# A change to a kernel

A Trainium2 kernel in Tile. Each change is traced through the code before it is run; then its result is given, and at the end why.

## The inputs

From the reference program:

~~~python
D_MODEL = 1024
BATCH = 1
SEQ = 128
DEPTH = 2
DEC_BATCH = 1
DEC_SEQ = 1024
PAST_LEN = 128
GRID_W = 64
N_EVEN = (DEPTH + 1) // 2
N_ODD = DEPTH // 2
EPS = 1e-6
H_A = 4
DH_A = D_MODEL // 8
W_A = H_A * DH_A
CHUNK_A = 128
FORGET_BIAS = 3.0
HQ_B = 8
HKV_B = 2
G_B = HQ_B // HKV_B
DH_B = D_MODEL // 16
W_B = HQ_B * DH_B
QBLOCK = 128
ROPE_THETA = 10000.0
H_C = 16
DH_C = D_MODEL // 16
W_C = H_C * DH_C
WIN_R_MAX = 8
WIN_C = 16
EVEN_SIZES = (W_A, W_A, W_A, W_A, 4 * H_A, W_B, HKV_B * DH_B, HKV_B * DH_B, W_A + W_B)
IN_EVEN = 4 * W_A + 4 * H_A + W_B + 2 * HKV_B * DH_B + W_A + W_B
IN_ODD = 4 * W_C
kernel_name = 'hybrid_mlstm_gqa_natten_diffusion_step'
_drawn_inputs = setup_inputs
def setup_inputs(seed: int = 0) -> dict:
    key = jax.random.key(seed)
    ks = jax.random.split(key, 32)
    nrm = lambda k, shape, s=1.0: s * jax.random.normal(k, shape, jnp.float32)
    gate_offset = jnp.tile(jnp.repeat(jnp.array([0.0, FORGET_BIAS], jnp.float32), H_A), 2)
    return {
        'x_prompt': nrm(ks[0], (BATCH, SEQ, D_MODEL)),
        'x_sample': nrm(ks[1], (DEC_BATCH, DEC_SEQ, D_MODEL)),
        'state_mlstm_C': nrm(ks[2], (DEC_BATCH, N_EVEN, 2, H_A, DH_A, DH_A), 0.1),
        'state_mlstm_n': nrm(ks[3], (DEC_BATCH, N_EVEN, 2, H_A, DH_A), 0.1),
        'state_mlstm_m': nrm(ks[4], (DEC_BATCH, N_EVEN, 2, H_A)),
        'cache_gqa_k': nrm(ks[5], (DEC_BATCH, N_EVEN, HKV_B, PAST_LEN, DH_B)),
        'cache_gqa_v': nrm(ks[6], (DEC_BATCH, N_EVEN, HKV_B, PAST_LEN, DH_B)),
        'cache_na_k': nrm(ks[7], (DEC_BATCH, N_ODD, H_C, PAST_LEN, DH_C)),
        'cache_na_v': nrm(ks[8], (DEC_BATCH, N_ODD, H_C, PAST_LEN, DH_C)),
        'c': nrm(ks[9], (DEC_BATCH, D_MODEL)),
        'c_ctx': nrm(ks[10], (D_MODEL,)),
        'w_mod': nrm(ks[11], (DEPTH, D_MODEL, 3 * D_MODEL), 0.5 * D_MODEL ** -0.5),
        'b_mod': nrm(ks[12], (DEPTH, 3 * D_MODEL), 0.01),
        'g_pre': 1.0 + nrm(ks[13], (DEPTH, D_MODEL), 0.05),
        'g_post': 1.0 + nrm(ks[14], (DEPTH, D_MODEL), 0.05),
        'w_in_ab': nrm(ks[15], (N_EVEN, D_MODEL, IN_EVEN), D_MODEL ** -0.5),
        'b_gates_ab': gate_offset + nrm(ks[16], (N_EVEN, 4 * H_A), 0.1),
        'g_hnorm_a': 1.0 + nrm(ks[17], (N_EVEN, W_A), 0.05),
        'g_qnorm_b': 1.0 + nrm(ks[18], (N_EVEN, DH_B), 0.05),
        'g_knorm_b': 1.0 + nrm(ks[19], (N_EVEN, DH_B), 0.05),
        'w_out_ab': nrm(ks[20], (N_EVEN, W_A + W_B, D_MODEL), (W_A + W_B) ** -0.5),
        'w_in_c': nrm(ks[21], (N_ODD, D_MODEL, IN_ODD), D_MODEL ** -0.5),
        'rpb_c': nrm(ks[22], (N_ODD, H_C, 2 * WIN_R_MAX - 1, 2 * WIN_C - 1), 0.1),
        'w_out_c': nrm(ks[23], (N_ODD, W_C, D_MODEL), W_C ** -0.5),
    }
def setup_inputs(seed=0):
    import zlib
    import numpy as np
    out = dict(_drawn_inputs(seed))
    spreads = {}
    factors = {'state_mlstm_C': 5.92,
     'state_mlstm_n': 21.922,
     'state_mlstm_m': 6.874,
     'cache_gqa_k': 8.0,
     'cache_gqa_v': 6.962,
     'g_post': 2.746,
     'g_hnorm_a': 4.561,
     'g_qnorm_b': 8.0,
     'rpb_c': 4.813}
    for name, (base, spread) in spreads.items():
        noise = np.random.default_rng([zlib.crc32(name.encode()), seed]).standard_normal(out[name].shape)
        drawn = base * np.exp(spread * noise) if base else spread * noise
        out[name] = __import__('jax').numpy.asarray(drawn.astype(out[name].dtype))
    for name, factor in factors.items():
        out[name] = (out[name] * factor).astype(out[name].dtype)
    return out
~~~

## The kernel

This version passes the check below. Parts that the changes do not touch are left out, as marked.

~~~python
import itertools
from contextlib import ExitStack, contextmanager
import numpy as np
import concourse.bass as bass
import concourse.tile as tile
from concourse import mybir
from concourse._compat import with_exitstack
F32 = mybir.dt.float32
F32R = mybir.dt.float32r
AF = mybir.ActivationFunctionType
ALU = mybir.AluOpType
AX = mybir.AxisListType
PSUM = bass.MemoryType.PSUM
DRAM = bass.MemoryType.DRAM
P = 128
D = 1024
KB = D // P
T = 1152
NT = 9
NC = 3
CW = 384
HA = 4
DHB = 64
EPS = 1e-6
NEG = -1e30
NSLOT = 34
BANKS = {"pj": 2, "s": 3, "tr": 1, "ptr": 1, "o": 1}
TOKG = ((2576, 256, "kv"), (2064, 256, "q0"), (2320, 256, "q1"))
def chunk_order(d):
    return list(range(8)) if d == 0 else list(range(7, -1, -1))
class Kern:
    def __init__(self, ctx, tc, a, dbg):
        self.tc, self.nc, self.a, self.dbg = tc, tc.nc, a, dbg
        mk = lambda n, **k: ctx.enter_context(tc.tile_pool(name=n, bufs=1, **k))
        self.cp = mk("const")
        self.up = mk("slots")
        self.wp = mk("stage")
        self.sp = mk("small")
        self.dp = mk("scratch", space=DRAM)
        self.pp = mk("psum", space=PSUM)
        self.uid = 0
        self.flip = 0
        self.turn = self.turn5 = 0
    @contextmanager
    def phase(self, n, *tags):
        with self.tc.tile_pool(name=self.name(n), bufs=1, reuse_waits="tile") as tp:
            self.tp = tp
            for t in tags:
                self.t(*t)
            yield
    def name(self, n):
        self.uid += 1
        return f"{n}_{self.uid}"
    def u(self, shape, dt=F32, n="u"):
        return self.up.tile(shape, dt, tag="u", bufs=NSLOT, name=self.name(n))
    def ytile(self):
        return self.up.tile([P, T], F32, tag="y", bufs=1, name=self.name("y"))
    def st(self, shape, dt=F32, n="st"):
        return self.wp.tile(shape, dt, tag="st", bufs=3, name=self.name(n))
    def t(self, tag, bufs, shape, dt=F32):
        return self.tp.tile(shape, dt, tag=tag, bufs=bufs, name=self.name(tag))
    def sm(self, w, n="sm"):
        return self.sp.tile([P, w], F32, tag=f"sm{(w + 15) // 16}", bufs=16, name=self.name(n))
    def smg(self, w):
        return self.sp.tile([P, 4], F32, tag="smg", bufs=16, name=self.name("smg"))[:, :w]
    def ring(self, n, bufs):
        ts = [self.u([P, 2, 512], n=n) for _ in range(bufs // 2)]
        turn = itertools.cycle([t[:, i] for t in ts for i in range(2)])
        return lambda: next(turn)
    def const(self, shape, n, dt=F32):
        return self.cp.tile(shape, dt, tag=n, name=n)
    def ps(self, tag, dt=F32):
        return self.pp.tile([P, 512], dt, tag=tag, bufs=BANKS[tag], name=self.name(tag))
    def evac(self, out, in_):
        self.flip ^= 1
        if self.flip:
            self.nc.scalar.copy(out, in_)
        else:
            self.nc.vector.tensor_copy(out, in_)
    def flipped(self, out, in_):
        self.nc.tensor.transpose(out, in_, self.ident)
    def split(self, hi, lo, src, eng_hi=None, eng_lo=None):
        nc = self.nc
        if eng_hi is nc.vector:
            nc.vector.tensor_copy(hi, src)
        else:
            nc.scalar.copy(hi, src)
        (eng_lo or nc.gpsimd).tensor_tensor(lo, src, hi.bitcast(F32), ALU.subtract)
    def raw(self):
        return self.wp.tile([P, D], F32, tag="raw", bufs=2, name=self.name("raw"))
    def weights(self, src, vec="", raw=None):
        nc = self.nc
        if raw is None:
            raw = self.raw()
            nc.sync.dma_start(raw, src)
        hi = self.u([P, D], F32R, "whi")
        lo = self.u([P, D], F32R, "wlo")
        self.split(hi, lo, raw, eng_hi=nc.vector if vec == "hi" else None, eng_lo=nc.vector if vec == "lo" else None)
        return hi, lo
    def rstd(self, out, ss, n):
        nc = self.nc
        w = ss.shape[-1]
        nc.gpsimd.tensor_scalar(out, ss, 1.0 / n, EPS, ALU.mult, ALU.add)
        nc.gpsimd.tensor_tensor(out, out, self.mhalf[:, :w], ALU.pow)
    def setup(self):
# ... lines 106 to 117 left out
        pt = self.ps("tr")
        nc.tensor.transpose(pt[:, :100], rows, self.ident[:100, :100])
        self.par = self.const([P, 100], "par")
        nc.vector.tensor_copy(self.par, pt[:, :100])
        th = self.sm(16)
        nc.scalar.activation(th, self.par[:, 0:16], AF.Tanh, scale=0.5)
        sl = self.sm(16)
        nc.vector.scalar_tensor_tensor(sl, th, 1.0, self.par[:, 0:16], ALU.add, ALU.mult)
        self.cT = self.const([P, KB, 32], "cT")
        nc.vector.memset(self.cT, 0.0)
        for r in range(2):
            nc.vector.tensor_scalar(self.cT[:, :, r], sl[:, r * KB : (r + 1) * KB], 0.5, None, ALU.mult)
        self.shift, self.scale = {}, {}
        self.csd = self.dp.tile([2 * KB, P], F32, name="csd")
        nc.vector.tensor_scalar(sl, sl, 0.5, None, ALU.mult)
        pt = self.ps("tr")
        nc.tensor.transpose(pt[: 2 * KB, :P], sl, self.ident)
        cr = self.st([2 * KB, P], n="cr")
        nc.vector.tensor_copy(cr, pt[: 2 * KB, :P])
        nc.sync.dma_start(self.csd, cr)
        self.x1d = self.dp.tile([T, D], F32, name="x1d")
        self.ggd = self.dp.tile([2, KB, 2, P], F32, name="ggd")
        self.rbd = self.dp.tile([2, NT, 8, P], F32, name="rbd")
        self.yd = self.dp.tile([8, P, T], F32, name="yd")
        self.gzd = self.dp.tile([4, P, T], F32, name="gzd")
    def mod_load(self, g):
        ws = []
        for q in range(4):
            wm = self.u([P, 2, 512], n="wm")
            self.nc.sync.dma_start(wm.rearrange("p a b -> p (a b)"), self.a["w_mod"][g, :, q * D : (q + 1) * D])
            ws.append(wm)
        return ws
    def mod_group(self, ws):
        nc = self.nc
        pm = self.ps("pj")
        for q, wm in enumerate(ws):
            for kk in range(2):
                k = 2 * q + kk
                b = 32 * (k % 4)
                nc.tensor.matmul(pm[b : b + 32, :], self.cT[:, k, :], wm[:, kk, :], start=k < 4, stop=k >= 4, tile_position=(0, b))
        acc = self.st([P, 512], n="acc")
        self.evac(acc, pm)
        return acc
    def mod_first(self, kind, g, ws):
        nc = self.nc
        m = (self.shift, self.scale)[kind][0]
        acc = self.mod_group(ws)
        p2 = self.ps("tr")
        for j in range(4):
            nc.tensor.matmul(p2[:, 2 * j : 2 * j + 2], acc[:, j * P : (j + 1) * P], self.sel, start=True, stop=True)
        nc.vector.tensor_copy(m[:, 4 * g : 4 * g + 4, :], p2[:, 0:8].rearrange("p (b r) -> p b r", r=2))
        self.mod_end(m, 0, kind, 4 * g, 4 * g + 4)
    def mod_end(self, m, l, kind, lo=0, hi=KB):
        nc = self.nc
        col = lambda c: self.par[:, c + lo : c + hi, None].to_broadcast([P, hi - lo, 2])
        m = m[:, lo:hi]
        nc.vector.tensor_tensor(m, m, col(16 + 24 * l + 8 * kind), ALU.add)
        if kind == 1:
            nc.vector.scalar_tensor_tensor(m, m, 1.0, col(64 + 8 * l), ALU.add, ALU.mult)
        if kind == 2:
            nc.vector.tensor_tensor(m, m, col(84 + 8 * l), ALU.mult)
            pt = self.ps("ptr")
            nc.tensor.transpose(pt[:16, :P], m.rearrange("p k r -> p (k r)"), self.ident)
            rows = self.st([16, P], n="gr")
            nc.vector.tensor_copy(rows, pt[:16, :P])
            nc.sync.dma_start(self.ggd[l].rearrange("k r p -> (k r) p"), rows)
    def mods_rest(self):
        nc, a = self.nc, self.a
        mp = self.const([P, 2, 4, KB, 2], "mp")
        junk = self.t("mj", 1, [P, 512])
        for hf in range(2):
            cb = self.t("cb", 1, [P, 2, 512])
            nc.sync.dma_start(cb.rearrange("p r (k f) -> p r k f", f=P), self.csd.rearrange("(o r k) f -> o r k f", o=1, r=2)[:, :, 4 * hf : 4 * hf + 4, :].to_broadcast([P, 2, 4, P]))
            for q in range(16):
                w = self.u([P, 2, 512], n="wm")
                nc.sync.dma_start(w.rearrange("p b k -> p (b k)"), a["w_modT"][hf, q])
                for b in range(2):
                    for r in range(2):
                        nc.vector.tensor_tensor_reduce(junk, w[:, b, :], cb[:, r, :], 1.0, 0.0, ALU.mult, ALU.add, mp[:, hf, q // 4, 2 * (q % 4) + b, r : r + 1])
                yield
        for j, (l, kind) in enumerate(((0, 2), (1, 0), (1, 1), (1, 2))):
            m = self.const([P, KB, 2], f"mod{l}{kind}")
            nc.vector.tensor_tensor(m, mp[:, 0, j], mp[:, 1, j], ALU.add)
            self.mod_end(m, l, kind)
            if kind < 2:
                (self.shift, self.scale)[kind][l] = m
    def chunk(self, n):
        return [(self.u([P, 3, CW], F32R, n + "h"), self.u([P, 3, CW], F32R, n + "l")) for _ in range(3)]
    def norm_in(self, xt, tmp, xn, eng=None):
        nc = self.nc
        ss = self.sm(1)
        nc.scalar.activation(tmp, xt, AF.Square, accum_out=ss)
        rs = self.sm(1)
        self.rstd(rs, ss, D)
        (eng or nc.vector).tensor_scalar(xn, xt, rs, 1.0, ALU.mult, ALU.mult)
# ... lines 213 to 228 left out
    def norm_out(self, l, h, i, xn, full):
# ... lines 230 to 233 left out
            pt = self.ps(("tr", "ptr")[g])
# ... lines 235 to 245 left out
        for kt, (hh, hl) in enumerate(h[i // 3]):
            n = 3 if kt < 2 else 2
            f = full[:, 3 * kt : 3 * kt + n, :]
            self.split(hh[:, :n, o : o + P], hl[:, :n, o : o + P], f, eng_lo=(nc.gpsimd, nc.vector, nc.vector)[kt])
    def act(self, h, k, c, lo=0, hi=CW):
        hh, hl = h[c][k // 3]
        return hh[:, k % 3, lo:hi], hl[:, k % 3, lo:hi]
    def feat(self, h, w, evac, chunks=range(NC)):
        for c in chunks:
            ps = self.ps("pj")
            self.feat_part(ps, h, w, c, range(KB))
            evac(c, ps[:, :CW])
    def feat_part(self, ps, h, w, c, ks):
        nc = self.nc
        whi, wlo = w
        for k in ks:
            hh, hl = self.act(h, k, c)
            a, b = whi[:, k * P : (k + 1) * P], wlo[:, k * P : (k + 1) * P]
            nc.tensor.matmul(ps[:, :CW], a, hh, start=k == 0, stop=False)
            nc.tensor.matmul(ps[:, :CW], a, hl, start=False, stop=False)
            nc.tensor.matmul(ps[:, :CW], b, hh, start=False, stop=k == KB - 1)
    def tok(self, h, i, rhs, width):
        c, o = i // 3, (i % 3) * P
        return self.rows_by(lambda k: self.act(h, k, c, o, o + P), rhs, width)
    def rows_by(self, lhs, rhs, width):
        nc = self.nc
        ps = self.ps("pj")
        for k in range(KB):
            hh, hl = lhs(k)
            a, b = rhs(k)
            nc.tensor.matmul(ps[:, :width], hh, a, start=k == 0, stop=False)
            nc.tensor.matmul(ps[:, :width], hh, b, start=False, stop=False)
            nc.tensor.matmul(ps[:, :width], hl, a, start=False, stop=k == KB - 1)
        return ps[:, :width]
    def silu_gate(self, out, ps):
        nc = self.nc
        th = self.st([P, CW], n="th")
        nc.scalar.activation(th, ps, AF.Tanh, scale=0.5)
        nc.gpsimd.tensor_scalar(th, th, 0.5, 0.5, ALU.mult, ALU.add)
        nc.vector.tensor_tensor(out, th, ps, ALU.mult)
    def gates_proj(self, h):
        nc, a = self.nc, self.a
        raw = self.st([P, KB, 16], n="graw")
        nc.sync.dma_start(raw.rearrange("p a b -> p (a b)"), a["w_gate"])
        wg = self.u([P, KB, 64], F32R, "wg")
        nc.vector.memset(wg.bitcast(F32), 0.0)
        self.split(wg[:, :, 0:16], wg[:, :, 32:48], raw)
        gT = self.u([16, T], n="gT")
        def part(ps, c, ks):
            for k in ks:
                hh, hl = self.act(h, k, c)
                nc.tensor.matmul(ps[:64, :CW], wg[:, k, :], hh, start=k == 0, stop=False)
                nc.tensor.matmul(ps[:64, :CW], wg[:, k, :], hl, start=False, stop=k == KB - 1)
        def end(c, ps):
            cross = self.st([16, CW], n="cross")
            nc.scalar.copy(cross, ps[32:48, :CW])
            for o, x, y in self.rows(gT, c, ps[0:16, :CW], cross):
                nc.vector.tensor_tensor(o, x, y, ALU.add)
        return gT, part, end
    def gates(self, gT):
# ... lines 306 to 310 left out
        line = self.t("line", 1, [1, 5, 72])
# ... lines 312 to 315 left out
        pt = self.ps("tr")
        for i in range(NT):
            nc.tensor.transpose(pt[:, i * 16 : (i + 1) * 16], gT[:, i * P : (i + 1) * P], self.ident[:16, :16])
        gt = tk[:, 0:144].rearrange("p (a b) -> p a b", b=16)
        nc.vector.tensor_copy(gt.rearrange("p a b -> p (a b)"), pt[:, : NT * 16])
        pr = self.ps("tr")
# ... lines 322 to 325 left out
        for kind in range(2):
# ... lines 327 to 329 left out
        for kind in range(2):
            pt = self.ps("tr")
# ... lines 332 to 345 left out
        A, WK, F, M, W = (q5[:, j, :] for j in range(5))
# ... lines 347 to 353 left out
        pc = self.ps("tr")
# ... lines 355 to 360 left out
        for s, order in dirs:
# ... lines 362 to 380 left out
        pa = self.ps("tr")
# ... lines 382 to 394 left out
        pt = self.ps("tr")
        for j in range(5):
            nc.tensor.transpose(pt[:, j * 72 : (j + 1) * 72], q5[:, j, :], self.ident[:72, :72])
        self.nat = self.const([P, 5, NT, 8], "nat")
# ... lines 399 to 403 left out
        pr = self.ps("tr")
        nc.tensor.matmul(pr[:, :180], self.rev, bw.rearrange("p a b -> p (a b)"), start=True, stop=True)
        nc.vector.tensor_copy(nv[:, :, 4:8], pr[:, :180].rearrange("p (a r) -> p a r", r=4))
        pt = self.ps("tr")
# ... lines 408 to 413 left out
    def states(self):
        nc, a = self.nc, self.a
        n0 = self.t("n0", 1, [8, P])
        nc.sync.dma_start(n0, a["n0"])
        pt = self.ps("tr")
        nc.tensor.transpose(pt[:, :8], n0, self.ident[:8, :8])
        self.n0T = self.const([P, 8], "n0T")
        nc.vector.tensor_copy(self.n0T, pt[:, :8])
    def by_cols(self, t):
        return t.rearrange("p (j r c) -> p j r c", r=16, c=8)
    def by_rows(self, t):
        return t.rearrange("p (r j c) -> p r j c", j=8, c=8)
    def rows(self, out, c, *ins):
        n = 3 if c < 2 else 2
        o = out[:, : 8 * P].rearrange("p (r j c) -> p j r c", j=8, c=8)[:, 3 * c : 3 * c + n]
        yield (o, *(self.by_cols(x[:, : n * P]) for x in ins))
        if c == 2:
            yield (out[:, 8 * P :], *(x[:, 2 * P :] for x in ins))
    def cols(self, t, ch):
        if ch == 8:
            return t[:, 8 * P :]
        return t[:, : 8 * P].rearrange("p (j r c) -> p r j c", j=8, r=16)[:, 2 * ch : 2 * ch + 2]
    def mlstm_proj(self, hd):
        nc = self.nc
        qT = self.u([P, T], n="qT")
        kT = self.u([P, T], n="kT")
        k = self.u([P, NT, P], n="k")
        vT = self.u([P, T], n="vT")
        v = self.u([P, NT, P + 1], n="v")
        gt = self.u([P, T], n="gate")
        def tok3(src, dst):
            for g in range(NC):
                pt = self.ps("ptr")
                for i in range(3):
                    s = (3 * g + i) * P
                    self.flipped(pt[:, i * P : (i + 1) * P], src[:, s : s + P])
                self.evac(dst[:, 3 * g : 3 * g + 3, 0:P], pt[:, :CW].rearrange("p (a b) -> p a b", b=P))
        def qev(c, ps):
            for o, x in self.rows(qT, c, ps):
                self.evac(o, x)
        def kev(c, ps):
            for o, x in self.rows(kT, c, ps):
                nc.scalar.activation(o, x, AF.Copy, scale=float(P) ** -0.5)
            if c == 2:
                tok3(kT, k)
        def vev(c, ps):
            for o, x in self.rows(vT, c, ps):
                self.evac(o, x)
            if c == 2:
                nc.vector.memset(v[:, :, P], 1.0)
                tok3(vT, v)
        def oev(c, ps):
            g = gt[:, c * CW : (c + 1) * CW]
            nc.scalar.activation(g, ps, AF.Tanh, scale=0.5)
            nc.gpsimd.tensor_scalar(g, g, 1.0, self.ghn[:, hd : hd + 1], ALU.add, ALU.mult)
        def zev(c, ps):
            z = self.st([P, CW], n="z")
            self.silu_gate(z, ps)
            g = gt[:, c * CW : (c + 1) * CW]
            nc.vector.tensor_tensor(g, g, z, ALU.mult)
        return (qT, kT, k, v, gt), (qev, kev, vev, oev, zev)
    def mlstm(self, hd, qT, kT, k, v, gt):
        nc, a = self.nc, self.a
        nat = self.nat
        P1 = P + 1
        cs = [self.u([P, 8, P1], n="cs") for _ in range(2)]
        order = [chunk_order(d) for d in range(2)]
        c0 = self.t("c0", 1, [P, 2, P])
        nc.sync.dma_start(c0, a["C0"].rearrange("(d h) v k -> h v d k", d=2)[hd])
        pt = self.ps("o")
        for d in range(2):
            self.flipped(pt[:, d * P : (d + 1) * P], c0[:, d, :])
        for d in range(2):
            nc.vector.tensor_copy(cs[d][:, order[d][0], 0:P], pt[:, d * P : (d + 1) * P])
            nc.gpsimd.tensor_copy(cs[d][:, order[d][0], P : P + 1], self.n0T[:, 4 * d + hd : 4 * d + hd + 1])
        def update(chs):
            kw = self.t("kw", 2, [P, 2, P])
            for d in range(2):
                nc.gpsimd.tensor_tensor(kw[:, d, :], k[:, chs[d], :], nat[:, 1, chs[d], 4 * d + hd : 4 * d + hd + 1].to_broadcast([P, P]), ALU.mult)
            pu = self.ps("o")
            for d in range(2):
                nc.tensor.matmul(pu[:, d * P1 : (d + 1) * P1], kw[:, d, :], v[:, chs[d], :], start=True, stop=True)
            return [pu[:, d * P1 : (d + 1) * P1] for d in range(2)]
        for i in range(7):
            up = update([order[d][i] for d in range(2)])
            for d in range(2):
                ch, nx = order[d][i], order[d][i + 1]
                nc.vector.scalar_tensor_tensor(cs[d][:, nx, :], cs[d][:, ch, :], self.ast[:, ch, 4 * d + hd : 4 * d + hd + 1], up[d], ALU.mult, ALU.add)
        up = update([8, 8])
        for d in range(2):
            r = 4 * d + hd
            cf = self.t("cf", 1, [P, P1])
            nc.vector.tensor_copy(cf, up[d])
            nc.sync.dma_start(a["out_n"][r : r + 1, :].rearrange("o k -> k o"), cf[:, P:])
            pt = self.ps("tr")
# ... lines 509 to 512 left out
        y = self.ytile()
        for g in range(NC):
            e = self.t("e", 3, [P, 2, CW])
            wb = self.t("e", 3, [P, 2, CW])
# ... lines 517 to 563 left out
            pt = self.ps("tr")
# ... lines 565 to 572 left out
        nc.sync.dma_start(self.yd[hd], y)
    def gqa_tables(self):
        nc, a = self.nc, self.a
        self.rope = self.u([P, 2, NT, DHB], n="rope")
        nc.sync.dma_start(self.rope.rearrange("p a b c -> p (a b c)"), a["rope"])
        self.gqk = self.const([P, 2, DHB], "gqk")
        for j, nm in enumerate(("g_qn", "g_kn")):
            nc.sync.dma_start(self.gqk[:, j, :], a[nm].to_broadcast([P, DHB]))
        nc.vector.tensor_scalar(self.gqk[:, 0, :], self.gqk[:, 0, :], 0.125, None, ALU.mult)
        rope, self.rope = self.rope, [self.u([P, 2, NT, DHB], n="rope"), self.rope]
        v4 = lambda x: x.rearrange("p i (x y z) -> p i x y z", x=2, y=2)
        for j in range(2):
            g = self.gqk[:, j, None, :].to_broadcast([P, NT, DHB])
            out = self.rope[j]
            nc.gpsimd.tensor_tensor(out[:, 0], rope[:, 0], g, ALU.mult)
            for hf in range(2):
                for x in range(2):
                    nc.gpsimd.tensor_tensor(v4(out[:, 1])[:, :, x, hf, :], v4(rope[:, 1])[:, :, x, hf, :], v4(g)[:, :, x, 1 - hf, :], ALU.mult)
    def norm_rope(self, ps, nh, j, i):
        nc = self.nc
        w = nh * DHB
        buf = self.t("nr", 3, [P, 3, 256])
        sq, t, t2 = (buf[:, q, :w] for q in range(3))
        hv = lambda x: x.rearrange("p (h d) -> p h d", d=DHB)
        ss = self.sm(nh)
        for hh in range(nh):
            nc.scalar.activation(hv(sq)[:, hh], hv(ps)[:, hh], AF.Square, accum_out=ss[:, hh : hh + 1])
        rs = self.sm(nh)
        self.rstd(rs[:, :nh], ss[:, :nh], DHB)
        nc.vector.tensor_tensor(hv(t), hv(ps), self.rope[j][:, 0, i, None, :].to_broadcast([P, nh, DHB]), ALU.mult)
        v5 = lambda x: x.rearrange("p (h x y z) -> p h x y z", x=2, y=2, z=16)
        sn = self.rope[j][:, 1, i, :].rearrange("p (x y z) -> p x y z", x=2, y=2)
        for hf in range(2):
            nc.vector.tensor_tensor(v5(t2)[:, :, :, hf, :], v5(ps)[:, :, :, 1 - hf, :], sn[:, None, :, hf, :].to_broadcast([P, nh, 2, 16]), ALU.mult)
        nc.vector.tensor_tensor(t, t, t2, ALU.add)
        nc.gpsimd.tensor_tensor(hv(t), hv(t), rs[:, :nh, None].to_broadcast([P, nh, DHB]), ALU.mult)
        return hv(t)
    def gqa_weights(self, g):
        a = self.a
        return [self.weights(a["w_tok"][g, :, q * D : (q + 1) * D], "lo") for q in range(2)]
    def key_stack(self, k, K, bank="ptr"):
        nc = self.nc
        pt = self.ps(bank)[:, :P]
        self.flipped(pt, k)
        same = lambda t, x: t[:, None, :].to_broadcast(list(x.shape)) if len(x.shape) > 2 else t
        for hh in range(2):
            b, r = slice(hh * DHB, hh * DHB + DHB), slice(DHB - hh * DHB, 2 * DHB - hh * DHB)
            hi = K[hh][b]
            nc.scalar.copy(hi, same(pt[b], hi))
            nc.vector.tensor_tensor(K[2][b], same(pt[b], hi), hi.bitcast(F32), ALU.subtract)
            nc.vector.tensor_copy(K[hh][r], hi.bitcast(F32))
    def key_stack2(self, k, cols):
        nc = self.nc
        kd = self.t("kd", 1, [P, 4, 2, DHB], F32R)
        hi = kd[:, 0:2, 0, :]
        nc.scalar.copy(hi, k)
        nc.gpsimd.tensor_tensor(kd[:, 2, :, :], k, hi.bitcast(F32), ALU.subtract)
        nc.vector.tensor_copy(kd[:, 0:2, 1, :], hi.bitcast(F32))
        pt = self.ps("ptr", F32R)
        for j in range(3):
            nc.tensor.transpose(pt[:, j * P : (j + 1) * P], kd[:, j].rearrange("p a b -> p (a b)"), self.identr)
        cols(pt[:, : 3 * P].bitcast(F32))
    def gqa_kv(self, h, w):
        nc, a = self.nc, self.a
        rhs = lambda k: tuple(x[:, (k % 4) * 256 : (k % 4 + 1) * 256] for x in w[k // 4])
        self.Kst = [self.u([P, T], F32R, n="Kst") for _ in range(3)]
        self.KstP = self.const([P, 3, P], "KstP", F32R)
        self.V = self.u([P, NT, P], n="V")
        self.VP = self.const([P, P], "VP")
        nc.sync.dma_start(self.V[:, 8, :].rearrange("p (h d) -> p h d", d=DHB), a["gv"].rearrange("h t d -> t h d"))
        for i in range(NT + 1):
            if i == NT - 2:
                ahead = self.gqa_weights(1)
            if i == NT:
                k = self.t("kc", 1, [P, 2, DHB])
                nc.sync.dma_start(k, a["gk"].rearrange("h t d -> t h d"))
            else:
                ps = self.tok(h, i, rhs, 256)
                k = self.norm_rope(ps[:, :P], 2, 1, i)
                nc.scalar.copy(self.V[:, i, :] if i < 8 else self.VP, ps[:, P:])
            if i == 8:
                nc.sync.dma_start(a["out_gk"].rearrange("h t d -> t h d"), k)
                nc.sync.dma_start(a["out_gv"].rearrange("h t d -> t h d"), self.VP.rearrange("p (h d) -> p h d", d=DHB))
            o = (8 if i == NT else i) * P
            self.key_stack(k.rearrange("p a b -> p (a b)"), [self.KstP[:, j] if i == 8 else self.Kst[j][:, o : o + P] for j in range(3)], ("tr", "ptr")[i % 2])
        return ahead
    def gqa_q(self, h, g, w, Qs, early):
        nc = self.nc
        ahead = None
        rhs = lambda k: tuple(x[:, (k % 4) * 256 : (k % 4 + 1) * 256] for x in w[k // 4])
        Q = []
        for i in range(NT):
            if i == NT - 4:
                ahead = self.gqa_weights(2) if g == 0 else self.gqa_gate(0)
            if i in (0, 2, 4, 6, 8) and g:
                n = len(early)
                q0 = Qs[0][n // 2][:, n % 2]
                early.append(self.gqa_scores([q0[:, hh] for hh in range(2)], 0, lambda s: self.u(s, n="pr")))
            ps = self.tok(h, i, rhs, 256)
            q = self.norm_rope(ps, 4, 0, i)
            pt = self.ps(("tr", "ptr")[i % 2])[:, :256]
            for j in range(2):
                self.flipped(pt[:, j * P : (j + 1) * P], q[:, 2 * j : 2 * j + 2].rearrange("p a b -> p (a b)"))
            if i % 2 == 0:
                Q.append(self.u([P, 2, 4, P], F32R, n="Q"))
            for hh in range(2):
                x = pt[hh * DHB : (hh + 1) * DHB].rearrange("p (a b) -> p a b", b=P)
                hi, lo = (Q[-1][r * DHB : (r + 1) * DHB, i % 2, hh::2, :] for r in (g, 1 - g))
                nc.scalar.copy(hi, x)
                nc.vector.tensor_tensor(lo, x, hi.bitcast(F32), ALU.subtract)
        return Q, ahead
    def zb(self, h):
        nc, a = self.nc, self.a
        for j in range(4):
            gz = self.u([P, T], n="gz")
            w = self.weights(a["w_ab"][20 + j], "lo")
            if j == 1:
                self.gqa_tables()
            if j == 3:
                ahead = self.gqa_weights(0)
            self.feat(h, w, lambda c, ps: self.silu_gate(gz[:, c * CW : (c + 1) * CW], ps))
            nc.sync.dma_start(self.gzd[j], gz)
        return ahead
    def gqa_terms(self, q, kv, K, o=slice(None)):
        b = slice(kv * DHB, (kv + 1) * DHB)
        return (q, K[kv][:, o]), (q[b], K[2][b, o])
    def gqa_scores(self, Q, kv, new):
        nc = self.nc
        prs = []
        zero = self.zero[:, 0:1].to_broadcast([P, CW])
        for hh in range(2):
            pr = new([P, NC, CW])
            m3 = self.smg(3)
            for c in range(NC):
                s = self.ps(['s', 's', 's'][self.turn5 % 3])
                self.turn5 += 1
                for part, (x, y) in enumerate(self.gqa_terms(Q[hh], kv, self.Kst, slice(c * CW, (c + 1) * CW))):
                    nc.tensor.matmul(s[:, :CW], x, y, start=part == 0, stop=part == 1)
                nc.vector.tensor_tensor_reduce(pr[:, c, :], s[:, :CW], zero, -1.0, -NEG, ALU.add, ALU.min, m3[:, c : c + 1])
            nm = self.smg(1)
            nc.vector.tensor_reduce(nm, m3, AX.X, ALU.min)
            r = self.smg(1)
            nc.scalar.activation(pr, pr, AF.Exp, bias=nm, scale=-1.0, accum_out=r)
            nc.vector.reciprocal(r, r)
            for c in range(NC):
                nc.gpsimd.tensor_scalar(pr[:, c, :], pr[:, c, :], r, 1.0, ALU.mult, ALU.mult)
            prs.append(pr)
        return prs
    def gqa_apply(self, prs, V, po, banks):
# ... lines 722 to 743 left out
    def gqa_gate(self, j):
        gz = self.u([P, T], n="gz")
        self.nc.sync.dma_start(gz, self.gzd[j])
        return gz
    def gqa(self, Q, gz, early, between):
        kv = lambda j: j // 2
        V = lambda t, j: t[..., kv(j) * DHB : (kv(j) + 1) * DHB]
# ... lines 751 to 753 left out
        def tiles():
            two = list(itertools.islice(todo, 2))
            return [early.pop(0) if early else self.gqa_scores(q(j, i), kv(j), place[i % 2]) for j, i in two]
# ... lines 757 to 772 left out
        return y
    def put_y(self, k, o, po, gz, y):
        nc = self.nc
        nc.vector.tensor_tensor(y[:, o], po[:, : o.stop - o.start], gz[:, o], ALU.mult)
        if k < KB - 1:
            nc.sync.dma_start(self.yd[k, :, o], y[:, o])
    def ctx_unit(self, S, V, po, tmp):
        nc = self.nc
        pr = tmp()[:, : 2 * P].rearrange("p (h k) -> p h k", h=2)
# ... lines 782 to 792 left out
        tr = self.ps("tr")
        for hh in range(2):
            self.flipped(tr[:, hh * P : (hh + 1) * P], pr[:, hh, :])
        pt = tmp()[:, : 2 * P]
# ... lines 797 to 800 left out
    def load_y(self, i, last=None, now=True):
# ... lines 802 to 804 left out
        y = self.wp.tile([P, KB, P], F32, tag="raw", bufs=2, name=self.name("y"))
        nc.sync.dma_start(y[:, :n], self.yd[:n, :, o].rearrange("k p t -> p k t"))
        hi = self.u([P, KB, P], F32R, "yh")
        lo = self.u([P, KB, P], F32R, "yl")
# ... lines 809 to 814 left out
    def w_out(self, l, j):
        return self.weights(self.a["w_out"][l, j], ("", "lo")[j % 2])
    def out_half(self, y, w, n, o, ss, gg):
        nc = self.nc
        part = lambda x, k: x[:, (k % 2) * 512 : (k % 2 + 1) * 512]
        ps = self.rows_by(lambda k: (y[0][:, k], y[1][:, k]), lambda k: tuple(part(x, k) for x in w[4 * n + k // 2]), 512)
        oh = o[:, n * 512 : (n + 1) * 512]
        nc.scalar.activation(oh, ps, AF.Square, accum_out=ss[:, n : n + 1])
        nc.vector.tensor_tensor(oh, ps, gg[:, n * 512 : (n + 1) * 512], ALU.mult)
    def out_end(self, o, ss, xt, out_ap, parts=1):
        nc = self.nc
        rs = self.sm(1)
        nc.gpsimd.tensor_tensor(rs, ss[:, 0:1], ss[:, 1:2], ALU.add)
        self.rstd(rs, rs, D)
        w = D // parts
        for j in range(parts):
            q = slice(j * w, (j + 1) * w)
            nc.vector.scalar_tensor_tensor(xt[:, q], o[:, q], rs, xt[:, q], ALU.mult, ALU.add)
            (nc.scalar if j % 2 else nc.sync).dma_start(out_ap[:, q], xt[:, q])
    def load_gg(self, l, r, gg):
        self.nc.sync.dma_start(gg.rearrange("p (k f) -> p k f", f=P), self.ggd[l : l + 1, :, r, :].to_broadcast([P, KB, P]))
        return gg
    def na_weights(self, p, b, raw=None):
        if raw is not None:
            self.nc.sync.dma_start(raw, self.a["w_c"][4 * p + b])
        return self.weights(self.a["w_c"][4 * p + b], raw=raw)
    def na_proj(self, h, p, w):
        nc, a = self.nc, self.a
        W = lambda b: self.na_weights(p, b)
# ... lines 844 to 849 left out
        gz = self.u([P, T], n="gz")
# ... lines 851 to 856 left out
        def vev(c, ps):
            vT = self.st([P, CW], n="vT")
            self.evac(vT, ps)
            pt = self.ps("ptr")
            for i in range(3):
                self.flipped(pt[:, i * P : (i + 1) * P], vT[:, i * P : (i + 1) * P])
            nc.vector.tensor_copy(v[:, 3 * c : 3 * c + 3, :].rearrange("p a b -> p (a b)"), pt[:, :CW])
        q = [self.u([P, T], F32R, n="q") for _ in range(2)]
        def qev(c, ps):
            o = slice(c * CW, (c + 1) * CW)
            for hh in range(2):
                b = hh * DHB
                hi, lo = q[hh][b : b + DHB, o], q[hh][DHB - b : 2 * DHB - b, o]
                nc.scalar.activation(hi, ps[b : b + DHB], AF.Copy, scale=0.125)
                nc.vector.scalar_tensor_tensor(lo, ps[b : b + DHB], 0.125, hi.bitcast(F32), ALU.mult, ALU.subtract)
# ... lines 872 to 875 left out
        def kx(pt):
            for j in range(3):
                self.evac(k[j][:, 0:12:4, :], pt[:, None, j * P : (j + 1) * P].to_broadcast([P, 3, P]))
# ... lines 879 to 888 left out
                tr = self.ps("ptr")
# ... lines 890 to 923 left out
        def terms(hh, j, k0, n):
            b = slice(hh * DHB, hh * DHB + DHB)
            qs = slice(j * P, (j + 1) * P)
            ks = lambda t: t[:, k0 : k0 + 4].rearrange("p (a b) k -> p b a k", a=2) if k0 in (2, 6) else t[:, k0 : k0 + n]
            return (q[hh][:, qs], ks(k[hh])), (q[hh][b, qs], ks(k[2][b]))
        return (terms, v, gz, vc), late
    def na_pair(self, p, terms, v, gz, vc):
        nc, a = self.nc, self.a
        bias = []
# ... lines 933 to 950 left out
    def na_unit(self, terms, v, vc, bias, j, po, alone):
# ... lines 952 to 954 left out
        at = int(k0 % 4 > 0)
# ... lines 956 to 960 left out
        for part in range(2):
# ... lines 962 to 974 left out
            tr = self.ps("ptr" if alone and hh else "tr")
# ... lines 976 to 980 left out
        for i in range(nk):
            for hh in range(2):
                b = hh * DHB
                vs = vc[:, b : b + DHB] if i == at else v[:, j0 + i - (i > at), b : b + DHB]
                nc.tensor.matmul(po[b : b + DHB, :], vs, pts[hh][:, i * P : (i + 1) * P], start=i == 0, stop=i == nk - 1, tile_position=(0, b))
    def run(self):
        nc, a = self.nc, self.a
        x = lambda i: a["x_sample"][i * P : (i + 1) * P, :] if i < 8 else a["x_prompt"]
        W = lambda hd, b: self.weights(a["w_ab"][5 * hd + b])
        with self.phase("front"):
            self.setup()
            xs = []
            def load(i):
                xt = self.raw() if i in (4, 5) else self.u([P, D], n="x")
                nc.sync.dma_start(xt, x(i))
                xs.append(xt)
            def scale(i):
                self.norm_in(xs[i], self.t("x", 3, [P, D]), xs[i], nc.gpsimd if 3 <= i < 6 else None)
            def norm(c, ks, *banks):
                self.norm_chunk(0, h, c, xs[3 * c : 3 * c + 3], ks, lambda k: banks[k % len(banks)], (1, 4, 6) if c else (6,))
            for kind in range(2):
                (self.shift, self.scale)[kind][0] = self.const([P, KB, 2], f"mod0{kind}")
            self.ghn = self.const([P, 4], "ghn")
            nc.vector.tensor_scalar(self.ghn, self.par[:, 80:84], 0.5, None, ALU.mult)
            h = [self.chunk("h") for _ in range(NC)]
            self.mod_first(0, 0, self.mod_load(0))
            for i in range(3):
                load(i)
                scale(i)
            self.mod_first(1, 0, self.mod_load(2))
            gT, gpart, gend = self.gates_proj(h)
            pr, evs = self.mlstm_proj(0)
            w = [W(0, 0), self.weights(a["w_ab"][1], "hi")]
            wm = [self.mod_load(g) for g in (1, 3)]
            raw = self.u([P, D], n="raw")
            nc.sync.dma_start(raw, a["w_ab"][2])
            norm(0, range(4), "ptr", "s", "s", "s")
            w.append(self.weights(None, raw=raw))
            acc = [self.ps("o")] + [self.ps("s") for _ in range(3)]
            part = [gpart] + [lambda ps, c, ks, w=w: self.feat_part(ps, h, w, c, ks) for w in w]
            for b in range(4):
                part[b](acc[b], 0, range(4))
            for kind in range(2):
                self.mod_first(kind, 1, wm[kind])
            for i in range(3, NT):
                load(i)
            for i in range(3, 6):
                scale(i)
            norm(0, range(4, KB), "ptr", "pj", "tr", "ptr")
            norm(1, range(KB), "tr", "ptr")
            for i in range(6, NT):
                scale(i)
            for c in range(NC):
                for b in range(4):
                    ps = self.ps("pj") if c else acc[b]
                    part[b](ps, c, range(0 if c else 4, KB))
                    (evs[b - 1] if b else gend)(c, ps[:, :CW])
                    if c == 1 and b == 0:
                        norm(2, range(KB), "tr", "ptr")
        rest = iter(())
        def blocks(hd, evs, bs):
            for b in bs:
                w = W(hd, b)
                for c in range(NC):
                    self.feat(h, w, evs[b], [c])
                    next(rest, None)
        with self.phase("a"):
            self.gates(gT)
            self.states()
            blocks(0, evs, (3, 4))
            nxt, evs = self.mlstm_proj(1)
            blocks(1, evs, (0, 1))
        with self.phase("mlstm", ("c0", 1, [P, 2, P]), ("e", 3, [P, 2, CW])):
            rest = self.mods_rest()
            for hd in range(HA):
                self.mlstm(hd, *pr)
                if hd < HA - 1:
                    pr = nxt
                    blocks(hd + 1, evs, (2, 3, 4))
                    if hd < HA - 2:
                        nxt, evs = self.mlstm_proj(hd + 2)
                        blocks(hd + 2, evs, (0, 1))
            for _ in rest:
                pass
        with self.phase("g", ("nr", 3, [P, 3, 256])):
            w = self.gqa_kv(h, self.zb(h))
            Q, early = [], []
            for g in range(2):
                q, w = self.gqa_q(h, g, w, Q, early)
                Q.append(q)
        gz, w = w, []
        with self.phase("gqa"):
            self.pt = self.ring("pt", 4)
            ahead = (w.append(self.w_out(0, k)) for k in range(KB))
            last = self.gqa(Q, gz, early, ahead)
        gg = [self.load_gg(0, 0, self.raw())]
        h = []
        with self.phase("out0"):
            new = lambda: self.t("x", 5, [P, D])
            ys = [self.load_y(i, last) for i in range(2)]
            for c in range(NC):
                tiles = range(3 * c, 3 * c + 3)
                if c < 2:
# ... lines 1084 to 1121 left out
            def out(i):
                if i in (0, 6):
                    gg.append(self.load_gg(1, i // 6, self.u([P, D], n="gg")))
                if i + 1 < NT:
                    ys.append(self.load_y(i + 1, last))
                xt = self.u([P, D], n="x")
                nc.sync.dma_start(xt, self.x1d[i * P : (i + 1) * P, :])
                o, ss = self.u([P, D], n="o"), self.sm(2)
                for n in range(2):
                    self.out_half(ys[i], w, n, o, ss, gg[i // 8])
                self.out_end(o, ss, xt, a["out_ys"][i * P : (i + 1) * P, :] if i < 8 else a["out_yp"], 1 + i // 8)
# ... lines 1133 to 1146 left out
def tile_kernel(ctx: ExitStack, tc: tile.TileContext, dbg=None, **a):
    Kern(ctx, tc, a, dbg).run()
def _by_cols(t):
    return np.ascontiguousarray(t.reshape(16, 8, 8, -1).transpose(1, 0, 2, 3)).reshape(t.shape)
def _by_rows(t):
    return np.ascontiguousarray(t.reshape(8, 16, 8, -1).transpose(1, 0, 2, 3)).reshape(t.shape)
# ... lines 1153 to 1165 left out
def _consts():
    c = np.zeros((P, 258), np.float32)
    c[:, :P] = np.eye(P)
    c[:, P : 2 * P] = np.eye(P)[::-1]
    for p in range(P):
        if p % 32 < 2:
            c[p, 2 * P + p % 32] = 1.0
    return c
def _bias_index():
    WR, WC, R, G = 8, 16, 16, 64
    def part(j, j0, j1):
        q = np.arange(P)
        qr, qc = q // 8, 8 * j + q % 8
        kk = np.arange((j1 - j0 + 1) * P)
        kr, kc = (kk % P) // 8, 8 * (j0 + kk // P) + kk % 8
        rs = np.clip(qr - WR // 2, 0, R - WR)[:, None]
        cs = np.clip(qc - WC // 2, 0, G - WC)[:, None]
        ok = (kr >= rs) & (kr < rs + WR) & (kc >= cs) & (kc < cs + WC)
        ix = (kr[None] - qr[:, None] + WR - 1) * (2 * WC - 1) + kc[None] - qc[:, None] + WC - 1
        return np.where(ok, ix, -1)
    zero = np.full((P, P), -2)
    (l, c, r), (c0, r0), (l7, c7) = (np.split(part(*j), j[2] - j[1] + 1, 1) for j in ((3, 2, 4), (0, 0, 1), (7, 6, 7)))
    return np.concatenate([zero, l, zero, c0, r0, l7, c, r, c7], 1)
def _blocks(w, cols, width=P):
    return np.stack([w[:, c : c + width].reshape(KB, P, width).transpose(1, 0, 2).reshape(P, KB * width) for c in cols])
def layout(i):
# ... lines 1192 to 1199 left out
    a["nk"], a["nv"] = g["cache_na_k"][0, 0], g["cache_na_v"][0, 0]
    a["params"] = np.concatenate(
        [g["c"].reshape(8, P), g["c_ctx"].reshape(8, P), g["b_mod"].reshape(48, P), g["g_pre"].reshape(16, P), g["g_hnorm_a"].reshape(4, P), g["g_post"].reshape(16, P)]
    )
    a["b_gates"] = np.tile(g["b_gates_ab"].reshape(2, 2, 4).transpose(0, 2, 1).reshape(8, 2), (NT, 1))
    a["g_qn"], a["g_kn"] = g["g_qnorm_b"], g["g_knorm_b"]
    a["w_mod"] = _blocks(g["w_mod"][0], range(0, 2 * D, 512), 512)
    wt = np.concatenate([g["w_mod"][0][:, 2 * D :], g["w_mod"][1]], 1).reshape(2, 512, 16, 2, P)
    a["w_modT"] = wt.transpose(0, 2, 4, 3, 1).reshape(2, 16, P, D)
    z = 2832
    cols = [o for h in range(HA) for o in (h * P, 512 + h * P, 1024 + h * P, 1536 + h * P, z + h * P)]
    a["w_ab"] = _blocks(w, cols + [z + 512 + j * P for j in range(4)])
    a["w_gate"] = _blocks(w, [2048], 16)[0]
    a["w_tok"] = _blocks(w, [c for c, _, _ in TOKG], 256)
    wo = np.stack([g["w_out_ab"][0], g["w_out_c"][0]]).reshape(2, 4, 2, P, 2, 512)
    a["w_out"] = wo.transpose(0, 4, 1, 3, 2, 5).reshape(2, KB, P, D)
    a["w_v"] = _blocks(g["w_in_c"][0], [2 * D + p * P for p in (1, 3, 5)], 256)
    a["w_c"] = _blocks(g["w_in_c"][0], [b * D + p * P for p in range(8) for b in range(4)])
    ix = _bias_index()
    rpb = g["rpb_c"][0].reshape(16, -1)
# ... lines 1220 to 1223 left out
OUTS = {
# ... lines 1225 to 1234 left out
SHAPES = [(1, P, D), (1, 1024, D), (1, 1, 2, 4, P, P), (1, 1, 2, 4, P), (1, 1, 2, 4), (1, 1, 2, P, DHB), (1, 1, 2, P, DHB), (1, 1, 16, P, DHB), (1, 1, 16, P, DHB)]
def finish(o):
    o = [np.asarray(x) for x in o]
    o[1] = _by_rows(o[1])
    return tuple(x.reshape(s) for x, s in zip(o, SHAPES))
def kernel(**inputs):
# ... lines 1241 to 1244 left out
    for n, v in layout(inputs).items():
        arrays[f"in_{n}_dram"] = v
        args[n] = nc.dram_tensor(f"in_{n}_dram", v.shape, F32, kind="ExternalInput").ap()
    for i, (n, shape) in enumerate(OUTS.items()):
        args[n] = nc.dram_tensor(f"out_{i}_dram", shape, F32, kind="ExternalOutput").ap()
# ... lines 1250 to 1254 left out
~~~

## The check

Each version is built for the chip and then run in the instruction-level simulator with its race detector on. The run must end, and the outputs must be finite and agree with the reference within bounds. A version can fail by a data race, a semaphore race, a deadlock, NaN or inf, wrong values, a read of memory that it has not written, or a refusal by the build. The simulator fills memory that was never written with NaN and refuses most reads of bytes that still belong to an earlier tile. Tile gives a tile its slot at its first write; tiles of one tag take their slots in the order in which the code first writes them, while other ready work may be reordered; a deadlock over slots is found when the kernel is built.

## Change 1, to the kernel above

~~~diff
--- before.py
+++ after.py
@@ -472,20 +472,23 @@
             g = gt[:, c * CW : (c + 1) * CW]
             nc.vector.tensor_tensor(g, g, z, ALU.mult)
         return (qT, kT, k, v, gt), (qev, kev, vev, oev, zev)
-    def mlstm(self, hd, qT, kT, k, v, gt):
+    def mlstm_start(self, hd):
         nc, a = self.nc, self.a
-        nat = self.nat
-        P1 = P + 1
-        cs = [self.u([P, 8, P1], n="cs") for _ in range(2)]
+        cs = [self.u([P, 8, P + 1], n="cs") for _ in range(2)]
         order = [chunk_order(d) for d in range(2)]
-        c0 = self.t("c0", 1, [P, 2, P])
+        c0 = self.const([P, 2, P], "c0")
         nc.sync.dma_start(c0, a["C0"].rearrange("(d h) v k -> h v d k", d=2)[hd])
-        pt = self.ps("o")
+        pt = self.ps("ptr")
         for d in range(2):
             self.flipped(pt[:, d * P : (d + 1) * P], c0[:, d, :])
         for d in range(2):
             nc.vector.tensor_copy(cs[d][:, order[d][0], 0:P], pt[:, d * P : (d + 1) * P])
             nc.gpsimd.tensor_copy(cs[d][:, order[d][0], P : P + 1], self.n0T[:, 4 * d + hd : 4 * d + hd + 1])
+        return cs, order
+    def mlstm(self, hd, cs, order, qT, kT, k, v, gt):
+        nc, a = self.nc, self.a
+        nat = self.nat
+        P1 = P + 1
         def update(chs):
             kw = self.t("kw", 2, [P, 2, P])
             for d in range(2):
@@ -656,7 +659,7 @@
             o = (8 if i == NT else i) * P
             self.key_stack(k.rearrange("p a b -> p (a b)"), [self.KstP[:, j] if i == 8 else self.Kst[j][:, o : o + P] for j in range(3)], ("tr", "ptr")[i % 2])
         return ahead
-    def gqa_q(self, h, g, w, Qs, early):
+    def gqa_q(self, h, g, w, Qs, early, fill):
         nc = self.nc
         ahead = None
         rhs = lambda k: tuple(x[:, (k % 4) * 256 : (k % 4 + 1) * 256] for x in w[k // 4])
@@ -669,6 +672,8 @@
                 q0 = Qs[0][n // 2][:, n % 2]
                 early.append(self.gqa_scores([q0[:, hh] for hh in range(2)], 0, lambda s: self.u(s, n="pr")))
             ps = self.tok(h, i, rhs, 256)
+            for _ in range(((), (2, 5, 8))[g].count(i)):
+                next(fill, None)
             q = self.norm_rope(ps, 4, 0, i)
             pt = self.ps(("tr", "ptr")[i % 2])[:, :256]
             for j in range(2):
@@ -681,18 +686,13 @@
                 nc.scalar.copy(hi, x)
                 nc.vector.tensor_tensor(lo, x, hi.bitcast(F32), ALU.subtract)
         return Q, ahead
-    def zb(self, h):
-        nc, a = self.nc, self.a
-        for j in range(4):
-            gz = self.u([P, T], n="gz")
-            w = self.weights(a["w_ab"][20 + j], "lo")
-            if j == 1:
-                self.gqa_tables()
-            if j == 3:
-                ahead = self.gqa_weights(0)
-            self.feat(h, w, lambda c, ps: self.silu_gate(gz[:, c * CW : (c + 1) * CW], ps))
-            nc.sync.dma_start(self.gzd[j], gz)
-        return ahead
+    def zb(self, h, j):
+        gz = self.u([P, T], n="gz")
+        w = self.weights(self.a["w_ab"][20 + j], "lo")
+        for c in range(NC):
+            self.feat(h, w, lambda c, ps: self.silu_gate(gz[:, c * CW : (c + 1) * CW], ps), [c])
+            yield
+        self.nc.sync.dma_start(self.gzd[j], gz)
     def gqa_terms(self, q, kv, K, o=slice(None)):
         b = slice(kv * DHB, (kv + 1) * DHB)
         return (q, K[kv][:, o]), (q[b], K[2][b, o])
@@ -1048,26 +1048,38 @@
             self.gates(gT)
             self.states()
             blocks(0, evs, (3, 4))
+        with self.phase("mlstm", ("e", 3, [P, 2, CW])):
+            start = self.mlstm_start(0)
             nxt, evs = self.mlstm_proj(1)
             blocks(1, evs, (0, 1))
-        with self.phase("mlstm", ("c0", 1, [P, 2, P]), ("e", 3, [P, 2, CW])):
             rest = self.mods_rest()
             for hd in range(HA):
-                self.mlstm(hd, *pr)
+                self.mlstm(hd, *start, *pr)
                 if hd < HA - 1:
                     pr = nxt
                     blocks(hd + 1, evs, (2, 3, 4))
+                    start = self.mlstm_start(hd + 1)
                     if hd < HA - 2:
                         nxt, evs = self.mlstm_proj(hd + 2)
                         blocks(hd + 2, evs, (0, 1))
             for _ in rest:
                 pass
         with self.phase("g", ("nr", 3, [P, 3, 256])):
-            w = self.gqa_kv(h, self.zb(h))
+            for j in range(3):
+                if j == 2:
+                    self.gqa_tables()
+                if j == 2:
+                    w = self.gqa_weights(0)
+                for _ in self.zb(h, j):
+                    pass
+            w = self.gqa_kv(h, w)
+            fill = (_ for j in range(3, 4) for _ in self.zb(h, j))
             Q, early = [], []
             for g in range(2):
-                q, w = self.gqa_q(h, g, w, Q, early)
+                q, w = self.gqa_q(h, g, w, Q, early, fill)
                 Q.append(q)
+            for _ in fill:
+                pass
         gz, w = w, []
         with self.phase("gqa"):
             self.pt = self.ring("pt", 4)
~~~

### Trace

**Step 1. The hunks in order.**
- Hunk 1 splits `mlstm_start(hd)` off `mlstm`. It fills two `cs` tiles (tag `u`) and reads `c0`, which moves from a phase tile to `self.const([P, 2, P], "c0")`. The transposes move from PSUM tag `o` to `ptr`.
- Hunk 2: `gqa_q` takes `fill`.
- Hunk 3: for `g == 1` and i = 2, 5, 8, one `next(fill, None)` runs after `self.tok`.
- Hunk 4: `zb` becomes a generator for one j, yielding after each of three chunks. `gqa_tables` and `gqa_weights(0)` leave it.
- Hunk 5, `run`: head 1's first blocks move into phase `mlstm`, behind `mlstm_start(0)`. Later starts come before the next projection. In phase `g`, zb j = 0..2 run first and j = 3 is handed to `fill`.

**Step 2. Who writes what `mlstm_start(0)` reads?** It reads `self.n0T`, written in `states()` by `nc.vector.tensor_copy(self.n0T, pt[:, :8])`, traced earlier in phase `a`. It reads `c0`, filled by the DMA just before. The `cs` columns P land through a gpsimd copy, SBUF to SBUF, which is legal for that engine. The PSUM read stays on vector. Both halves of `cs[d][:, order[d][0], :]` are written before `mlstm` reads chunk `ch` at i = 0. This closes.

**Step 3. `c0` in the const pool, four times under one tag.** Its bytes are 2·128·4 = 1024 per partition, taken from const and removed from phase `mlstm`. The single buffer of the tag passes from head to head. The last readers of head hd are the two transposes, issued inside the same call, so for this buffer the next DMA waits only on those. Whether a repeated name matters is not shown, so nothing rests on it.

**Step 4. Bank `ptr` for the start.** It has one buffer. The pt tile is written by two transposes into columns 0..255 and is read by vector copies. The neighbours `tok3` in `kev`/`vev` also fill and empty `ptr` within one call. No tile of `ptr` is held across another, so the tag turns over.

**Step 5. Slots in phase `mlstm`.** h takes 3·3·2 = 18. Head 0's set keeps qT, kT, k, v, gt = 5, giving 23, and `cs` gives 25. Head 1's blocks 0 and 1 add qT, kT, k = 28, plus two weights = 30, or 32 with the next pair in flight. The limit is 34. Those weights release after their own matmuls, with no dependence on `mlstm`. For hd = 1, the start comes before `mlstm_proj(2)`'s tiles, and head 0's set has its last readers in `mlstm(0)`, traced earlier. No wait on a later tile is found.

**Step 6. zb j = 0..2.** Each call holds h 18, gz 1, weights 2 = 21. At j = 2 the tables add 2 and `gqa_weights(0)` adds 4, giving 27. gz is stored after the third chunk because the `for` loop exhausts the generator. `gqa_gate(0)` at g = 1, i = 5 reads `gzd[0]`, written long before. `gzd[3]` is stored when `for _ in fill: pass` resumes the generator, before `gqa` is traced. The data order closes.

**Step 7. What is in tag `u` when g = 1 begins?** The tiles with readers still to come are:
- h: 18, read by `tok(h, i, ...)` for all i.
- Kst: 3 and V: 1, read in the scores and in `gqa`. `KstP` and `VP` are const.
- rope: `self.rope[0]` only. `self.rope[1]` was last read with j = 1 in `gqa_kv`. That is 1.
- w from `gqa_weights(2)`: two calls of hi and lo = 4.
- Q of g = 0: tiles at i = 0, 2, 4, 6, 8 = 5. `early` reads indices 0 and 1 of the dimension of 4, and the whole list goes on to `gqa`.

The sum is 18 + 4 + 1 + 4 + 5 = 32.

**Step 8. Does the old order survive 34?** At g = 1, i = 0 the scores write two `pr` tiles, giving 34. They are kept in `early`. `Q[-1]` of i = 0 would be the 35th and waits. In the old code chunk 0's last readers are the matmuls of `tok(h, 2, ...)`. Those need only a `pj` bank, and `norm_rope(0)` and `norm_rope(1)` empty the two banks into `nr` (3 buffers). So tok(2) runs, six slots come back, and Q gets one. By i = 5 the gate is again the 35th tile and chunk 1 comes back at tok(5). The count of 32 agrees with a kernel fitted to 34.

**Step 9. The same point with `fill`.** Now chunk 0 has a later reader: the first `next(fill, None)` at i = 2 runs `self.weights(..., "lo")`, then `self.feat(h, w, ..., [c])` with c = 0. First writes to `u` in code order are:
- i = 0: pr, pr (33, 34), then Q (35).
- i = 2: pr, pr (36, 37).
- fill: whi, wlo (38, 39), then gz in the evac (40).

feat c = 0 cannot read `whi` until tile 38 has a slot, and that comes after Q (35). Q needs a slot freed by somebody. Is there any source other than chunk 0?

**Step 10. Other possible releases.**
- w(2), 4 slots: its last readers are tok(8)'s matmuls. tok(3) takes a `pj` tile after fill's `ps = self.ps("pj")` in code order, and fill's bank gets its first write from a matmul that needs whi. So tok(3) never starts.
- Chunks 1 and 2: read by tok(3..8) and by fill at i = 5 and 8, all behind the same point.
- rope[0]: read by `norm_rope` up to i = 8.
- Q of g = 0, the first `pr` pair, Kst, V: read in `gqa`, later still.

No slot returns. The chain is closed: Q (35) waits for a slot, chunk 0 waits for fill's matmuls, those wait for whi (38), and whi waits behind Q (35). Reordering ready work does not help, because the first writes of one tag keep their order.

**Step 11. Is the count safe against an error?** Serving whi and wlo before any release needs 39 slots against 34. An overcount of five would be needed. Even crediting rope and one spare tile would not reach it. The omitted lines of `gqa` could alter only when Q and `pr` are read, which is after `gqa_q` in any case.

**Step 12. Remaining places.** After g = 1, draining `fill` only issues the store of gz. The `smg` tiles and the three `s` banks are untouched. In `silu_gate`, gpsimd works on SBUF `th` only, and the PSUM operand goes to vector, so no engine rule is crossed.

**Step 13. Weighing.** The moved mlstm start and the moved zb blocks keep their data order. The delayed j = 3 projection lengthens the life of chunk 0 past tiles that need its slots, and this holds on every schedule. The forecast is a slot cycle in tag `u` at g = 1, i = 0..2, found while the kernel is built.

Verdict before the run: it deadlocks (chance of passing: 6 in 100).

### Result

The version deadlocked.

~~~text
DeadlockException: Deadlock detected!
Tile raw_1250_7268 (needed by I-7269, InstDMACopy from kernel.py::95) is waiting for a slot of tag 'raw' of pool 'stage' (bufs=2); all of that tag's slots are held by raw_1247_7262, raw_832_5335.
Tile s_825_5289 (needed by I-5290, InstMatmult from kernel.py::710) is waiting for a slot of tag 's' of pool 'psum' (bufs=3); all of that tag's slots are held by s_818_5267, s_819_5271, s_820_5275.
Tile Q_810_5214 (needed by I-5215, InstTensorCopy from kernel.py::686) is waiting for a slot of tag 'u' of pool 'slots' (bufs=34); all of that tag's slots are held by Kst_678_4252, Kst_679_4253, Kst_680_4254, Q_740_4739, Q_751_4832, Q_762_4925, Q_779_5030, Q_790_5123, V_681_4256, hh_10_115, hh_12_117, hh_14_119, hh_16_121, hh_18_123, hh_20_125, hh_22_127, hh_24_129, hh_8_113, hl_11_116, hl_13_118, hl_15_120, hl_17_122, hl_19_124, hl_21_126, hl_23_128, hl_25_130, hl_9_114, pr_791_5128, pr_798_5150, rope_661_4134, whi_764_4932, whi_767_4938, wlo_765_4933, wlo_768_4939.
Tile tr_840_5384 (needed by I-5385, InstMatmult from kernel.py::81) is waiting for a slot of tag 'tr' of pool 'psum' (bufs=1); all of that tag's slots are held by tr_809_5211.
If the tiles on a line above must be live at the same time, raise bufs= for their tag or give some of them another tag.
  line 1262, in kernel: with tile.TileContext(nc, schedule_with_timeline_sim=True) as tc:
~~~

## Trying a fix

Steps 9 to 11 found this: `Q_810` is the 35th tile of tag `u`, behind `pr_791`, `pr_798` and all 18 `hh`/`hl`. A repair must run `fill` before `g == 1`; moving it into `g == 0`, before `gqa_weights(2)`, keeps the interleaving.

~~~diff
--- before.py
+++ after.py
@@ -673,5 +673,5 @@
                 early.append(self.gqa_scores([q0[:, hh] for hh in range(2)], 0, lambda s: self.u(s, n="pr")))
             ps = self.tok(h, i, rhs, 256)
-            for _ in range(((), (2, 5, 8))[g].count(i)):
+            for _ in range(((0, 2, 4, 4), ())[g].count(i)):
                 next(fill, None)
             q = self.norm_rope(ps, 4, 0, i)
~~~

After `gqa_kv`, h, `Kst`, V, one rope and w(1) make 27; the fill adds 3 and Q three by i = 4, so 33. The second `next` at i = 4 traces the store, so those 3 return before `gqa_weights(2)` reaches 34. Chunk 0 again ends at tok(2) of g = 1. Remaining risk: `c0` costs later phases 1024 bytes per partition, and omitted lines hide their exact total; that looks small. Chance of passing: 87 in 100.

The patched version passed the check.

The run confirms that the slot cycle is gone; the patched version was not run on a chip. The patch cures the fault and gives up the overlap at `g == 1`: the projection now fills trips 0, 2 and 4 of `g == 0`, and the last `for _ in fill` finds nothing left. "A repair must run `fill` before `g == 1`" is too strong: another tag for its tiles would also cut the cycle, given space.

## Why change 1 failed

By the stated check, a tile takes its slot at its first write, and the tiles of one tag are first written in code order. A late reader of a shared tile therefore must not need slots of its tag that queue behind a tile which only that release can serve. Before the change, chunk 0 ended at `tok(h, 2, ...)` of `g == 1`, which needed no new slot of `u`.

On a chip. The build stops while the instructions are being ordered, so no program exists and nothing reaches a chip.

The trace in hindsight. Step 9 decided it, on step 7's count of 32. The message confirms that count plus the first `pr` pair.

Step 8 is false in "By i = 5 the gate is again the 35th tile". With chunk 0 gone the old order holds 26. The pairs and Qs of i = 0 and 2 bring 32, the pair of i = 4 brings 34, its Q is the 35th, and the gate is the 36th. The verdict does not depend on it.

Step 12's remark that the `s` banks are untouched holds for the edit, yet they appear in the blocked set as a result of missing `pr` slots. Steps 3 to 5 on the moved start agree with both runs: the message names no `cs`, `c0` or `ptr` tile, and the patched version keeps the start code and passes. The trace named no second fault, and the run showed none.

To carry over. When work that reads a shared tile group is moved into a later loop whose slots depend on releasing that group, list the tag's first writes in code order from the start of that loop: here the tile that waits is the Q of i = 0, two trips before the new reader. Check that the slots of that tag which the new reader needs come before the first tile that waits for the release, or that some other release can serve the tile that waits and the reader's tiles.
